# A change to a kernel

A Trainium2 kernel in Tile for eight cores. Each change is traced through the code before it is run; then its result is given, and at the end why.

## The inputs

From the reference program:

~~~python
D_MODEL = 2048
BATCH = 1
SEQ = 512
DEPTH = 2
CHUNK = 64
N_MEM = 256
N_A_LAYERS = DEPTH // 2
N_B_LAYERS = DEPTH - N_A_LAYERS
D_RNN = 3 * D_MODEL // 4
RNN_BLOCK = 128
N_RNN_BLOCKS = D_RNN // RNN_BLOCK
CONV_WIDTH = 4
LRU_C = 8.0
SB_HEAD_DIM = 128
D_SB = 3 * D_MODEL // 4
N_SB_HEADS = D_SB // SB_HEAD_DIM
N_MEM_HEADS = 4
MEM_HEAD_DIM = 128
D_MEM = N_MEM_HEADS * MEM_HEAD_DIM
D_MIX = D_RNN + D_MEM
Q_BLOCK = 128
EPS = 1e-6
kernel_name = "yoco_rglru_stickbreaking_memory_trunk"
_drawn_inputs = setup_float32
def setup_float32(seed: int = 0) -> dict:
    key = jax.random.key(0)
    ks = jax.random.split(key, 24)
    f32 = jnp.float32
    def normal(k, shape, scale):
        return jax.random.normal(k, shape, f32) * scale
    def gain(k, shape):
        return 1.0 + 0.02 * jax.random.normal(k, shape, f32)
    a_pow = jax.random.uniform(ks[13], (N_A_LAYERS, D_RNN), f32, 0.9, 0.999)
    s = a_pow ** (1.0 / LRU_C)
    lru_lambda = jnp.log(s) - jnp.log1p(-s)
    return {
        "x": normal(ks[0], (BATCH, SEQ, D_MODEL), 1.0),
        "mem": normal(ks[1], (BATCH, N_MEM, D_MODEL), 1.0),
        "mem_norm": gain(ks[2], (D_MODEL,)),
        "w_mem_kv": normal(ks[3], (DEPTH, D_MODEL, 2 * D_MEM), D_MODEL ** -0.5),
        "norm_a": gain(ks[4], (N_A_LAYERS, D_MODEL)),
        "w_in_a": normal(ks[5], (N_A_LAYERS, D_MODEL, 2 * D_RNN + 2 * D_MEM), D_MODEL ** -0.5),
        "conv_w": normal(ks[6], (N_A_LAYERS, CONV_WIDTH, D_RNN), CONV_WIDTH ** -0.5),
        "conv_b": normal(ks[7], (N_A_LAYERS, D_RNN), 0.01),
        "w_rec_gate": normal(ks[8], (N_A_LAYERS, N_RNN_BLOCKS, RNN_BLOCK, RNN_BLOCK), RNN_BLOCK ** -0.5),
        "b_rec_gate": normal(ks[9], (N_A_LAYERS, D_RNN), 0.01),
        "w_in_gate": normal(ks[10], (N_A_LAYERS, N_RNN_BLOCKS, RNN_BLOCK, RNN_BLOCK), RNN_BLOCK ** -0.5),
        "b_in_gate": normal(ks[11], (N_A_LAYERS, D_RNN), 0.01),
        "lru_lambda": lru_lambda,
        "w_out_a": normal(ks[12], (N_A_LAYERS, D_MIX, D_MODEL), D_MIX ** -0.5),
        "kv_norm": gain(ks[14], (D_MODEL,)),
        "w_kv": normal(ks[15], (D_MODEL, 2 * D_SB), D_MODEL ** -0.5),
        "norm_b": gain(ks[16], (N_B_LAYERS, D_MODEL)),
        "w_in_b": normal(ks[17], (N_B_LAYERS, D_MODEL, 2 * D_SB + 2 * D_MEM), D_MODEL ** -0.5),
        "w_out_b": normal(ks[18], (N_B_LAYERS, D_SB + D_MEM, D_MODEL), (D_SB + D_MEM) ** -0.5),
        "final_norm": gain(ks[19], (D_MODEL,)),
    }
def setup_float32(seed=0):
    import zlib
    import numpy as np
    out = dict(_drawn_inputs(seed))
    spreads = {}
    factors = {'mem_norm': 8.0,
     'norm_a': 6.601,
     'b_rec_gate': 8.0,
     'b_in_gate': 8.0,
     'kv_norm': 8.0,
     'norm_b': 8.0,
     'final_norm': 2.916}
    for name, (base, spread) in spreads.items():
        noise = np.random.default_rng([zlib.crc32(name.encode()), seed]).standard_normal(out[name].shape)
        drawn = base * np.exp(spread * noise) if base else spread * noise
        out[name] = __import__('jax').numpy.asarray(drawn.astype(out[name].dtype))
    for name, factor in factors.items():
        out[name] = (out[name] * factor).astype(out[name].dtype)
    return out
def setup_inputs():
    return {k: jnp.asarray(v).astype(jnp.bfloat16) for k, v in setup_float32(0).items()}
~~~

## The kernel

This version passes the check below.

~~~python
import ml_dtypes
import numpy as np
import concourse.bass as bass
import concourse.tile as tile
from concourse import mybir
BF = mybir.dt.bfloat16
F32 = mybir.dt.float32
H = mybir.dt.float16
ALU = mybir.AluOpType
AF = mybir.ActivationFunctionType
AX = mybir.AxisListType
D = 2048
EPS = 1e-6
SCALE = 128 ** -0.5
ALL8 = ("core_a", "core_b", "hbm")
CH = [(0, 256), (256, 256)]
GRP = [[0, 1], [2], [3]]
def input_shard_spec():
    return {
        "w_mem_kv": ("core_a", None, ("core_b", "hbm")),
        "w_out_a": (None, None, ALL8),
        "w_out_b": (None, None, ALL8),
        "final_norm": (ALL8,),
    }
def kernel(tc, ins, outs):
    nc = tc.nc
    with (
        tc.sbuf_pool(name="per", bufs=1) as per,
        tc.sbuf_pool(name="wk", bufs=2) as wk,
        tc.psum_pool(name="ps", bufs=2) as ps,
    ):
        E = mybir.EngineType
        with tc.manual_schedule(engines={E.PE, E.Activation, E.DVE, E.Pool, E.SP}):
            body(tc, nc, ins, outs[0], per, wk, ps)
def run(g):
    for _ in g:
        pass
class Weaver:
    def __init__(self):
        self.bgs = []
    def spawn(self, g):
        self.bgs.append([g, 0])
    def step(self, b):
        if callable(b[1]):
            assert b[1]()
            b[1] = 0
        n = next(b[0], None)
        if n is None:
            self.bgs.remove(b)
            return False
        b[1] = n if callable(n) else b[1] + n
        return True
    def tick(self, w):
        for b in list(self.bgs):
            if callable(b[1]):
                if not b[1]():
                    continue
                b[1] = 0
            b[1] -= w
            while not callable(b[1]) and b[1] <= 0 and self.step(b):
                pass
    def join(self, g):
        for b in list(self.bgs):
            if b[0] is g:
                while self.step(b):
                    pass
    def main(self, g):
        for w in g:
            self.tick(w)
def hook(g, n, fn):
    for i, w in enumerate(g):
        yield w
        if i + 1 == n:
            fn()
def body(tc, nc, ins, out, per, wk, ps):
    V, S, G, PE = nc.vector, nc.scalar, nc.gpsimd, nc.tensor
    def P(shape, dt, name):
        return per.tile(shape, dt, name=name)
    def acc(name):
        return ps.tile([128, 2, 256], F32, name=name, tag="acc", bufs=2)
    def misc(shape, dt, name):
        return ps.tile(shape, dt, name=name, tag="misc", bufs=2)
    def obank(name):
        return ps.tile([128, 2, 128], F32, name=name, tag="oo", bufs=2)
    def tp(shape, name, dt=H):
        return ps.tile(shape, dt, name=name, tag="tp", bufs=2)
    pid = nc.sync.partition_id()
    hi = pid // 6
    off_x = nc.sync.snap(pid * 256 + hi * 1536)
    off_g = nc.sync.snap(pid * 256 + hi * 512 + 1536)
    off_k = nc.sync.snap(pid % 6 * 256)
    off_v = nc.sync.snap(off_k + 1536)
    off_b = nc.sync.snap(pid % 6 * 2)
    off_d = nc.sync.snap(pid * 256)
    off_s = nc.sync.snap(pid * 128)
    par = PE.snap(PE.partition_id() % 2)
    eye = np.eye(128, dtype=np.float32)
    later = np.where(np.arange(128)[None, :] >= np.arange(128)[:, None], -1e20, 0.0)
    cbt = nc.inline_tensor(np.concatenate([eye, later], axis=1).astype(ml_dtypes.bfloat16), "cbt")
    sel = np.zeros((8, 128, 4), np.float32)
    for r in range(8):
        rec = 1.0 if r < 6 else 0.0
        sel[r, :, 0] = -rec / 16.0
        sel[r, :, 1] = (1.0 - rec) * 0.5
        sel[r, :, 2] = rec * -0.5
    selt = nc.inline_tensor(sel.reshape(1024, 4), "selt")
    consts = P([128, 256], BF, "consts")
    zeros = P([128, 256], BF, "zeros")
    V.memset(zeros[:], 0.0)
    warmed = []
    def warm(n):
        warmed.append(n)
        w = misc([128, 256], F32, f"warm{len(warmed)}")
        for _ in range(n):
            PE.matmul(w[:], lhsT=zeros[:, 0:128], rhs=zeros[:], start=True, stop=True)
    S.dma_start(out=consts[:], in_=cbt[:, :])
    ident, nmask = consts[:, 0:128], consts[:, 128:256]
    selc = P([128, 4], F32, "selc")
    def nat(name):
        return wk.tile([128, D], BF, name=name, tag="nat", bufs=4)
    def W(name):
        return P([128, 16, 256], BF, name)
    def kview(ap):
        return ap.rearrange("(k p) n -> p k n", p=128)
    last = []
    def load(dst, src):
        i = nc.sync.dma_start(out=dst, in_=src)
        if len(last) >= 4:
            tc.add_manual_dep(i.ins, last[-4].ins.name,
                              mybir.DependencyInfo(mybir.DependencyClass.Sync, mybir.DependencyReason.DATA),
                              reason="keep the DMA queues short")
        last.append(i)
    def load_w(w, view, step=4):
        for k in range(0, 16, step):
            load(w[:, k:k + step, :], view[:, k:k + step, :])
    def load_t(t, view):
        for j in range(2):
            load(t[:, 1024 * j:1024 * j + 1024], view[:, 1024 * j:1024 * j + 1024])
    xf, mf = ins["x"][0], ins["mem"][0]
    wmk = wk.tile([128, 16, 256], BF, name="wmk", tag="wmk", bufs=1)
    wax, wag, woa = W("wax"), W("wag"), W("woa")
    raw = {n: W(n) for n in ("wkk", "wkv", "wbq", "wbg")}
    wkk, wkv, wbq, wbg = (raw[n][:].bitcast(H) for n in ("wkk", "wkv", "wbq", "wbg"))
    xo = P([128, 4, 256], BF, "xo")
    wri = P([128, 2, 2, 128], BF, "wri")
    fg = P([128, 256], BF, "fg")
    pt = P([32, 128], BF, "pt")
    ptb = P([48, 128], BF, "ptb")
    own = wk.tile([128, D], BF, name="own", tag="tr")
    ssq = P([128, 2], F32, "ssq")
    dmp = wk.tile([128, D], BF, name="dmp", tag="tr")
    def gain_rows(dst, n):
        v = ins[n][0] if len(ins[n].shape) == 2 else ins[n][:]
        S.dma_start(out=dst, in_=v.rearrange("(k p) -> k p", p=128))
    gain_rows(pt[16:32, :], "mem_norm")
    gain_rows(pt[0:16, :], "norm_a")
    mt = [nat(f"mt{i}") for i in range(2)]
    xt = [nat(f"xt{i}") for i in range(2)]
    wmv = kview(ins["w_mem_kv"][0])
    wia = kview(ins["w_in_a"][0])
    load(mt[0][:, 0:1024], mf[0:128, 0:1024])
    load(mt[1][:, 0:1024], mf[128:256, 0:1024])
    load(own[0:64, :], xf[bass.ds(nc.sync.snap(pid * 64), 64), :])
    load(own[64:96, :], mf[bass.ds(nc.sync.snap(pid * 32), 32), :])
    load(mt[0][:, 1024:2048], mf[0:128, 1024:2048])
    load(mt[1][:, 1024:2048], mf[128:256, 1024:2048])
    S.activation(dmp[0:96, 0:1024], own[0:96, 0:1024], AF.Square, accum_out=ssq[0:96, 0:1])
    off_ks = S.snap(S.partition_id() % 6 * 256)
    for u in range(2):
        S.dma_start(out=ptb[32 + 4 * u:36 + 4 * u, :], in_=ins["conv_w"][0, :, bass.ds(off_ks + 128 * u, 128)])
    row = 40
    for n in ["conv_b", "b_rec_gate", "b_in_gate", "lru_lambda"]:
        S.dma_start(out=ptb[row:row + 2, :],
                    in_=ins[n][0, bass.ds(off_ks, 256)].rearrange("(u p) -> u p", u=2))
        row += 2
    gain_rows(ptb[0:16, :], "kv_norm")
    gain_rows(ptb[16:32, :], "norm_b")
    load_w(wmk, wmv)
    for i in range(2):
        load_t(xt[i], xf[128 * i:128 * i + 128, :])
    load_w(wax, wia[:, :, bass.ds(off_x, 256)])
    nc.sync.dma_start(out=selc[:], in_=selt[bass.ds(off_s, 128), :])
    nc.sync.dma_start(out=wri[:, 0], in_=ins["w_rec_gate"][0, bass.ds(off_b, 2)].rearrange("u p n -> p u n"))
    nc.sync.dma_start(out=wri[:, 1], in_=ins["w_in_gate"][0, bass.ds(off_b, 2)].rearrange("u p n -> p u n"))
    for i in range(2, 4):
        xt.append(nat(f"xt{i}"))
        load_t(xt[i], xf[128 * i:128 * i + 128, :])
    load_w(wag, wia[:, :, bass.ds(off_g, 256)])
    kvv = kview(ins["w_kv"][:, :])
    wib = kview(ins["w_in_b"][0])
    load_w(raw["wkk"], kvv[:, :, bass.ds(off_k, 256)])
    load_w(woa, kview(ins["w_out_a"][0]))
    load(xo[:], xf[:, bass.ds(off_d, 256)].rearrange("(a p) n -> p a n", p=128))
    load_w(raw["wbq"], wib[:, :, bass.ds(off_x, 256)])
    load_w(raw["wkv"], kvv[:, :, bass.ds(off_v, 256)])
    load_w(raw["wbg"], wib[:, :, bass.ds(off_g, 256)])
    load(fg[:], ins["final_norm"][:].partition_broadcast(128))
    identh = P([128, 128], H, "identh")
    ident32 = P([128, 128], F32, "ident32")
    ones32 = P([128, 128], F32, "ones32")
    ones1 = P([128, 1], BF, "ones1")
    mhalf = P([128, 2], F32, "mhalf")
    V.memset(ones32[:], 1.0)
    V.memset(ones1[:], 1.0)
    V.memset(mhalf[:], -0.5)
    V.tensor_copy(out=ident32[:], in_=ident)
    V.tensor_copy(out=identh[:], in_=ident)
    GA, GM, GK, GB, CW, CB, BR, LAM = 0, 16, 32, 48, 64, 72, 74, 78
    prm = P([128, 128], F32, "prm")
    def gains():
        t = tp([128, 32], "prm_ps", BF)
        PE.transpose(t[:], pt[:], ident[0:32, 0:32])
        V.tensor_copy(out=prm[:, 0:32], in_=t[:])
    hb = P([128, 4], F32, "hb")
    lam = prm[:, LAM:LAM + 2]
    la1, la2, sp = P([128, 2], F32, "la1"), P([128, 2], F32, "la2"), P([128, 2], F32, "sp")
    c1, c2 = P([128, 2], F32, "c1"), P([128, 2], F32, "c2")
    cdg = P([128, 8, 128], BF, "cdg")
    def lru_params():
        t = tp([128, 48], "prm_ps2", BF)
        PE.transpose(t[:], ptb[:], ident[0:48, 0:48])
        V.tensor_copy(out=prm[:, 32:80], in_=t[:])
        S.activation(la1[:], lam, AF.Abs)
        S.activation(la2[:], la1[:], AF.Exp, scale=-1.0)
        S.activation(la1[:], la2[:], AF.Ln, bias=1.0)
        S.activation(la2[:], la2[:], AF.Tanh)
        V.tensor_scalar(hb[:], prm[:, BR:BR + 4], 0.5, None, op0=ALU.mult)
        V.tensor_scalar(sp[:], lam, -1.0, 0.0, op0=ALU.mult, op1=ALU.max)
        for i in range(8):
            V.tensor_scalar(cdg[:, i, :], ident, prm[:, CW + i:CW + i + 1], None, op0=ALU.mult)
        V.tensor_add(sp[:], sp[:], la1[:])
        V.tensor_scalar(c1[:], sp[:], -8.0, None, op0=ALU.mult)
        V.tensor_scalar(c2[:], sp[:], -4.0, None, op0=ALU.mult)
    kvall = P([128, 8, 512], H, "kvall")
    yall = [P([128, 8, 2 * n], H, f"yall{c}") for c, (_, n) in enumerate(CH)]
    hall = [P([128, 8, 2 * n + 2 * (n // 128)], H, f"hall{c}") for c, (_, n) in enumerate(CH)]
    rall = P([128, 8, 96], F32, "rall")
    shared = [rall, kvall] + yall + hall
    def half(t, g):
        f = t[:].rearrange("p r n -> p (r n)")
        w = t.shape[1] * t.shape[2] // 2
        return f[:, w * g:w * g + w].rearrange("p (r n) -> p r n", r=8)
    ydst = [yall[0][:], half(yall[1], 0), half(yall[1], 1)]
    fdst = [hall[0][:], half(hall[1], 0), half(hall[1], 1)]
    def split(dst, src):
        d = dst.rearrange("p (t s) -> p t s", s=2)
        V.tensor_scalar(d[:, :, 0], src, 1.0 / D, None, op0=ALU.mult)
        V.scalar_tensor_tensor(d[:, :, 1], src, 1.0 / D, d[:, :, 0], op0=ALU.mult, op1=ALU.subtract)
    def rstd_of(ssq, n, name, scale=1.0):
        ms = wk.tile([128, 2], F32, name=f"ms_{name}", tag="ms")
        rs = P([128, 2], F32, f"rs_{name}")
        V.tensor_scalar(ms[:, 0:n], ssq, scale, EPS, op0=ALU.mult, op1=ALU.add)
        G.tensor_tensor(rs[:, 0:n], ms[:, 0:n], mhalf[:, 0:n], op=ALU.pow)
        return rs
    def rows(rs, nt, name):
        dg = wk.tile([128, 2, 128], F32, name=f"dg{name}", tag="sq")
        rp = misc([128, 256], F32, f"rp{name}")
        for t in range(nt):
            V.tensor_scalar(dg[:, t, :], ident32[:], rs[:, t:t + 1], None, op0=ALU.mult)
            PE.matmul(rp[:, 128 * t:128 * t + 128], lhsT=ones32[:], rhs=dg[:, t, :], start=True, stop=True)
        R = wk.tile([128, 256], F32, name=f"R{name}", tag="R")
        S.activation(R[:, 0:128 * nt], rp[:, 0:128 * nt], AF.Copy)
        return R
    def transposes(tiles, gain, dst, name):
        for k0 in range(0, 16, 4):
            t = ps.tile([128, 4, 256], BF, name=f"tp_{name}{k0}", tag="oo" if k0 % 8 and name != "x1" else "tp", bufs=2)
            for k in range(4):
                for i in range(2):
                    PE.transpose(t[:, k, 128 * i:128 * i + 128],
                                 tiles[i][:, 128 * (k0 + k):128 * (k0 + k) + 128], ident)
                yield 1
            for k in range(4):
                gcol = prm[:, gain + k0 + k:gain + k0 + k + 1]
                if k0 % 8:
                    S.activation(dst[:, k0 + k, :], t[:, k, :], AF.Copy, scale=gcol)
                else:
                    V.tensor_scalar(dst[:, k0 + k, :], t[:, k, :], gcol, None, op0=ALU.mult)
    def proj(a, w, src, n):
        for u in range(2):
            for k in range(16):
                PE.matmul(a[:, u, 0:n], lhsT=w[:, k, 128 * u:128 * u + 128], rhs=src(k),
                          start=(k == 0), stop=(k == 15))
                yield 1
    def mem_scores(qs, layer, name, tag):
        sc = []
        for u in range(2):
            s = ps.tile([128, 2, 256], F32, name=f"ms_{name}{u}", tag=tag, bufs=2)
            for t in range(2):
                PE.matmul(s[:, t, :], lhsT=qs[u][:, 128 * t:128 * t + 128],
                          rhs=kvall[:, bass.ds(par + 4 * layer, 1), 256 * u:256 * u + 256].rearrange("p a n -> p (a n)"),
                          start=True, stop=True)
            mx = wk.tile([128, 2], F32, name=f"mx_{name}{u}", tag="mx")
            V.tensor_reduce(mx[:], s[:], axis=AX.X, op=ALU.max)
            V.tensor_scalar(mx[:], mx[:], -SCALE, None, op0=ALU.mult)
            sc.append((s, mx))
        return sc
    def mem_exp(smx, name):
        s, mx = smx
        p = wk.tile([128, 2, 256], H, name=f"p_{name}", tag="p")
        l = wk.tile([128, 2], F32, name=f"l_{name}", tag="l")
        for t in range(2):
            S.activation(p[:, t, :], s[:, t, :], AF.Exp, bias=mx[:, t:t + 1], scale=SCALE, accum_out=l[:, t:t + 1])
        return p, l
    def mem_norm(p, l):
        V.reciprocal(l[:], l[:])
        for t in range(2):
            V.tensor_scalar(p[:, t, :], p[:, t, :], l[:, t:t + 1], None, op0=ALU.mult)
    def mem_flip(p, name):
        pT = tp([128, 2, 256], f"pT_{name}")
        for t in range(2):
            for m in range(2):
                PE.transpose(pT[:, m, 128 * t:128 * t + 128], p[:, t, 128 * m:128 * m + 128], identh)
        pTs = wk.tile([128, 2, 256], H, name=f"pTs_{name}", tag="pTs")
        V.tensor_copy(out=pTs[:], in_=pT[:])
        return pTs
    with tc.collective(
        replica_groups=[list(range(8))], shared_outs=[t[:] for t in shared], sems=6 + 2 * len(GRP)
    ) as cc:
        free = list(cc.sems)
        def gather(dst, src):
            s = free.pop(0)
            inc = cc.remote_dma_broadcast_einops(dst, src, remote_sem=s, repeat="R p f -> S p R f")
            return lambda: cc.wait_inc(s, inc, acquire=[dst])
        mT = wk.tile([128, 16, 256], H, name="mT", tag="uT")
        V.scalar_tensor_tensor(dmp[0:96, 1024:D], own[0:96, 1024:D], 1.0, own[0:96, 1024:D],
                               op0=ALU.mult, op1=ALU.mult, accum_out=ssq[0:96, 1:2])
        ms0, rs0 = P([128, 1], F32, "ms0"), P([128, 1], F32, "rs0")
        V.tensor_add(ms0[0:96, :], ssq[0:96, 0:1], ssq[0:96, 1:2])
        V.tensor_scalar(ms0[0:96, :], ms0[0:96, :], 1.0 / D, EPS, op0=ALU.mult, op1=ALU.add)
        G.tensor_tensor(rs0[0:96, :], ms0[0:96, :], mhalf[0:96, 0:1], op=ALU.pow)
        dg0 = P([128, 96], F32, "dg0")
        rp0 = misc([128, 96], F32, "rp0")
        rown = P([128, 96], F32, "rown")
        uTs = [None, None]
        W_ = Weaver()
        def x_in(c):
            uTs[c] = wk.tile([128, 16, 256], H, name=f"uT{c}", tag="uT")
            yield from transposes(xt[2 * c:2 * c + 2], GA, uTs[c], f"x{c}")
        warm(30)
        trm = transposes(mt, GM, mT, "m")
        for _ in range(4):
            next(trm)
        gains()
        for _ in range(4):
            next(trm)
        V.tensor_scalar(dg0[0:96, :], ident32[0:96, 0:96], rs0[0:96, :], None, op0=ALU.mult)
        PE.matmul(rp0[:], lhsT=ones32[0:96, :], rhs=dg0[0:96, :], start=True, stop=True)
        V.tensor_copy(out=rown[:], in_=rp0[:])
        got_r = gather(rall[:], rown[:])
        run(trm)
        lru_params()
        am = acc("am")
        W_.spawn(x_in0 := x_in(0))
        W_.main(proj(am, wmk, lambda k: mT[:, k, :], 256))
        W_.join(x_in0)
        got_r()
        def rx(c):
            return rall[:, 4 * c:4 * c + 4, 0:64]
        def byrow(t):
            return t.rearrange("p (a b) -> p a b", b=64)
        kvo = P([128, 512], H, "kvo")
        for u in range(2):
            V.tensor_mul(kvo[:, 256 * u:256 * u + 256].rearrange("p (a b) -> p a b", b=32),
                         am[:, u, :].rearrange("p (a b) -> p a b", b=32), rall[:, :, 64:96])
        wob = wk.tile([128, 16, 256], BF, name="wob", tag="wmk", bufs=1)
        load_w(wob, kview(ins["w_out_b"][0]))
        got_kv = gather(kvall[:], kvo[:])
        vms = P([128, 2, 2, 2, 128], H, "vms")
        def mem_values(layer):
            t = tp([128, 2, 2, 128], f"vt{layer}")
            for u in range(2):
                for m in range(2):
                    PE.transpose(t[:, u, m, :],
                                 kvall[:, bass.ds(par + 4 * layer + 2, 1), 256 * u + 128 * m:256 * u + 128 * m + 128]
                                 .rearrange("p a n -> p (a n)"), identh)
            V.tensor_scalar(vms[:, layer], t[:], selc[:, 1:2], None, op0=ALU.mult)
        xh = P([128, 2, 3 + 512], H, "xh")
        V.memset(xh[:, :, 0:3], 0.0)
        hprev = [None, None]
        ctx = [dict() for _ in CH]
        def a_x(c):
            t0, n = CH[c]
            ax = acc(f"ax{c}")
            yield from proj(ax, wax, lambda k: uTs[c][:, k, :], n)
            for u in range(2):
                V.tensor_mul(byrow(xh[:, u, 3 + t0:3 + t0 + n]), byrow(ax[:, u, :]), rx(c))
        def a_g(c):
            t0, n = CH[c]
            d = ctx[c]
            ag = acc(f"ag{c}")
            yield from proj(ag, wag, lambda k: uTs[c][:, k, :], n)
            gr = wk.tile([128, 2, 256], F32, name=f"gra{c}", tag="gr")
            for u in range(2):
                V.tensor_mul(byrow(gr[:, u, :]), byrow(ag[:, u, :]), rx(c))
            d["gr"] = d["gra"] = gr
        def a_chain(c):
            t0, n = CH[c]
            d = ctx[c]
            if c == 0:
                got_kv()
            yield 5
            xc = wk.tile([128, 2, 256], H, name=f"xc{c}", tag="xc")
            for u in range(2):
                cv = misc([128, 256], F32, f"cv{c}{u}")
                for w in range(4):
                    PE.matmul(cv[:], lhsT=cdg[:, 4 * u + w, :], rhs=xh[:, u, t0 + w:t0 + w + n],
                              start=(w == 0), stop=(w == 3))
                V.tensor_scalar(xc[:, u, :], cv[:], prm[:, CB + u:CB + u + 1], None, op0=ALU.add)
            yield 5
            tr = wk.tile([128, 2, 2, 256], F32, name=f"tr{c}", tag="tr")
            for u in range(2):
                gt = misc([128, 2, 256], F32, f"gt{c}{u}")
                for q in range(2):
                    PE.matmul(gt[:, q, :], lhsT=wri[:, q, u, :], rhs=xc[:, u, :], start=True, stop=True)
                for q in range(2):
                    S.activation(tr[:, q, u, :], gt[:, q, :], AF.Tanh, bias=hb[:, 2 * q + u:2 * q + u + 1], scale=0.5)
            if c == 0:
                mem_values(0)
            qs = [xh[:, u, 3 + t0:3 + t0 + n] for u in range(2)]
            sc = mem_scores(qs, 0, f"a{c}", "oo")
            aa = wk.tile([128, 2, 256], F32, name=f"aa{c}", tag="aa")
            a2 = wk.tile([128, 2, 256], F32, name=f"a2{c}", tag="a2")
            th = wk.tile([128, 2, 256], F32, name=f"th{c}", tag="th")
            for u in range(2):
                S.activation(aa[:, u, :], tr[:, 0, u, :], AF.Exp, bias=c2[:, u:u + 1], scale=c2[:, u:u + 1])
                S.activation(th[:, u, :], tr[:, 0, u, :], AF.Tanh, bias=c2[:, u:u + 1], scale=c2[:, u:u + 1])
            ix = tr[:, 1]
            V.scalar_tensor_tensor(ix, tr[:, 1], 1.0, xc[:], op0=ALU.add, op1=ALU.mult)
            pl = [mem_exp(sc[u], f"a{c}{u}") for u in range(2)]
            yield 16
            V.tensor_mul(a2[:], aa[:], aa[:])
            V.scalar_tensor_tensor(a2[:], a2[:], 1.0, th[:], op0=ALU.add, op1=ALU.mult)
            for u in range(2):
                mem_norm(*pl[u])
            yield 16
            pT = [mem_flip(pl[u][0], f"a{c}{u}") for u in range(2)]
            if c == 1:
                yield lambda: "got_h" in ctx[0]
            yield lambda: d.get("gr") is not None
            gr = d["gr"]
            tg = wk.tile([128, 2, 256], F32, name=f"tg{c}", tag="tg")
            S.activation(tg[:], gr[:], AF.Tanh, scale=0.5)
            S.activation(a2[:], a2[:], AF.Sqrt, scale=selc[:, 0:1])
            V.scalar_tensor_tensor(tg[:], tg[:], 1.0, gr[:], op0=ALU.add, op1=ALU.mult)
            yield 4
            V.tensor_mul(ix, ix, a2[:])
            om = misc([128, 2, 256], F32, f"om{c}")
            for u in range(2):
                for m in range(2):
                    PE.matmul(om[:, u, :], lhsT=vms[:, 0, u, m, :], rhs=pT[u][:, m, :], start=(m == 0), stop=(m == 1))
            hh = ix
            for u in range(2):
                init = 0.0 if c == 0 else hprev[u]
                V.tensor_tensor_scan(hh[:, u, :], aa[:, u, :], tr[:, 1, u, :], init, op0=ALU.mult, op1=ALU.add)
                hprev[u] = hh[:, u, n - 1:n]
            yy = wk.tile([128, 2, 256], H, name=f"yy{c}", tag="yy")
            V.tensor_add(th[:], om[:], hh[:])
            V.tensor_mul(yy[:], th[:], tg[:])
            d["got_y"] = gather(yall[c][:], yy[:].rearrange("p u n -> p (u n)"))
        hms = []
        def out_a(c):
            t0, n = CH[c]
            nt = n // 128
            ah = acc(f"ah{c}")
            for j in range(2):
                for t in range(nt):
                    PE.matmul(ah[:, j, 128 * t:128 * t + 128], lhsT=xo[:, t0 // 128 + t, 128 * j:128 * j + 128],
                              rhs=ident, start=(t == 0), stop=False)
                for k in range(16):
                    r, u = k // 2, k % 2
                    PE.matmul(ah[:, j, :], lhsT=woa[:, k, 128 * j:128 * j + 128],
                              rhs=yall[c][:, r, n * u:n * u + n], start=False, stop=(k == 15))
                    yield 1
            hm = P([128, 2 * n + 2 * nt], H, f"hm{c}")
            sq = wk.tile([128, 2, 256], BF, name=f"sq{c}", tag="sq")
            S.activation(sq[:], ah[:], AF.Square)
            V.tensor_copy(out=hm[:, 0:2 * n], in_=ah[:].rearrange("p u n -> p (u n)"))
            pss = misc([128, 2], F32, f"pss{c}")
            for t in range(nt):
                for j in range(2):
                    PE.matmul(pss[:, t:t + 1], lhsT=sq[:, j, 128 * t:128 * t + 128], rhs=ones1[:],
                              start=(j == 0), stop=(j == 1))
            split(hm[:, 2 * n:], pss[:, 0:nt])
            ctx[c]["got_h"] = gather(hall[c][:], hm[:])
            hms.append(hm)
        kT = P([128, 2, 512], H, "kT")
        vv = [P([128, 256], H, f"vv{j}") for j in range(4)]
        def fold(n, w, col, eng, ks=range(16)):
            for k in ks:
                eng.tensor_scalar(w[:, k, :], raw[n][:, k, :], prm[:, col + k:col + k + 1], None, op0=ALU.mult)
        def hk(c):
            n = CH[c][1]
            return lambda k: hall[c][:, k // 2, n * (k % 2):n * (k % 2) + n]
        def b_rows(c):
            n = CH[c][1]
            d = ctx[c]
            ss = wk.tile([128, 2], F32, name=f"ss{c}", tag="ss")
            V.tensor_reduce(ss[:], hall[c][:, :, 2 * n:].rearrange("p r (t s) -> p t r s", s=2), axis=AX.XY, op=ALU.add)
            rs = rstd_of(ss[:], 2, f"b{c}")
            d["R"] = rows(rs, 2, f"b{c}")
            vsc = wk.tile([128, 2], F32, name=f"vsc{c}", tag="vsc")
            V.tensor_scalar(vsc[:], rs[:], selc[:, 2:3], None, op0=ALU.mult)
            d["vsc"] = vsc
        def b_k(c):
            t0, n = CH[c]
            d = ctx[c]
            ak = acc(f"ak{c}")
            yield from hook(proj(ak, wkk, hk(c), n), 20, lambda: b_rows(c))
            for u in range(2):
                V.tensor_mul(kT[:, u, t0:t0 + n], ak[:, u, :], d["R"][:])
        def b_q(c):
            t0, n = CH[c]
            d = ctx[c]
            qT = d["qT"] = wk.tile([128, 2, 256], H, name=f"qT{c}", tag="qT")
            aq = acc(f"aq{c}")
            yield from proj(aq, wbq, hk(c), n)
            for u in range(2):
                V.tensor_mul(qT[:, u, :], aq[:, u, :], d["R"][:])
        def b_v(c):
            t0, n = CH[c]
            d = ctx[c]
            for t in range(n // 128):
                av = acc(f"av{c}{t}")
                for k in range(16):
                    PE.matmul(av[:, 0, :], lhsT=hk(c)(k)[:, 128 * t:128 * t + 128], rhs=wkv[:, k, :],
                              start=(k == 0), stop=(k == 15))
                    yield 1
                S.activation(vv[t0 // 128 + t][:], av[:, 0, :], AF.Copy, scale=d["vsc"][:, t:t + 1])
            d["v"] = True
        def b_g(c):
            t0, n = CH[c]
            d = ctx[c]
            ag = acc(f"bg{c}")
            yield from proj(ag, wbg, hk(c), n)
            gr = wk.tile([128, 2, 256], F32, name=f"gr{c}", tag="gr")
            for u in range(2):
                V.tensor_mul(gr[:, u, :], ag[:, u, :], d["R"][:])
            tg = wk.tile([128, 2, 256], F32, name=f"tgb{c}", tag="tg")
            S.activation(tg[:], gr[:], AF.Tanh, scale=0.5)
            V.scalar_tensor_tensor(gr[:], tg[:], 1.0, gr[:], op0=ALU.add, op1=ALU.mult)
            d["gr"] = gr
        def stick_z(c, t, u):
            d = ctx[c]
            i = CH[c][0] // 128 + t
            nk = 128 * (i + 1)
            z = misc([128, 512], F32, f"z{c}{u}{t}")
            PE.matmul(z[:, 0:nk], lhsT=d["qT"][:, u, 128 * t:128 * t + 128], rhs=kT[:, u, 0:nk], start=True, stop=False)
            PE.matmul(z[:, nk - 128:nk], lhsT=ident, rhs=nmask, start=False, stop=True)
            kp = wk.tile([128, 512], F32, name=f"kp{c}{u}{t}", tag="a2")
            S.activation(kp[:, 0:nk], z[:, 0:nk], AF.Sigmoid, scale=-SCALE)
            return kp
        def stick_w(c, t, u, kp):
            i = CH[c][0] // 128 + t
            nk = 128 * (i + 1)
            sc = wk.tile([128, 513], F32, name=f"sc{c}{u}{t}", tag="th")
            V.memset(sc[:, nk:nk + 1], 1.0)
            V.tensor_tensor_scan(sc[:, nk - 1::-1], kp[:, nk - 1::-1], kp[:, nk - 1::-1], 1.0,
                                 op0=ALU.mult, op1=ALU.min)
            wq = wk.tile([128, 512], H, name=f"wq{c}{u}{t}", tag="sq")
            V.scalar_tensor_tensor(wq[:, 0:nk], kp[:, 0:nk], 1.0, sc[:, 1:nk + 1], op0=ALU.subtract, op1=ALU.mult)
            return wq
        def stick_t(c, t, u, wq):
            i = CH[c][0] // 128 + t
            wt = tp([128, 4, 128], f"wt{c}{u}{t}")
            for j in range(i + 1):
                PE.transpose(wt[:, j, :], wq[:, 128 * j:128 * j + 128], identh)
            ws = wk.tile([128, 4, 128], H, name=f"ws{c}{u}{t}", tag="xc")
            S.activation(ws[:, 0:i + 1, :], wt[:, 0:i + 1, :], AF.Copy)
            return ws
        def stick_pv(c, t, u, ws, pTs):
            d = ctx[c]
            i = CH[c][0] // 128 + t
            if u == 0:
                d[f"oo{t}"] = obank(f"oo{c}{t}")
            oo = d[f"oo{t}"]
            for m in range(2):
                PE.matmul(oo[:, u, :], lhsT=vms[:, 1, u, m, :], rhs=pTs[u][:, m, 128 * t:128 * t + 128],
                          start=(m == 0), stop=False)
            for j in range(i + 1):
                PE.matmul(oo[:, u, :], lhsT=vv[j][:, 128 * u:128 * u + 128], rhs=ws[:, j, :],
                          start=False, stop=(j == i))
        sent = []
        def send_y(c, t, yy, off, last_t):
            d = ctx[c]
            if c == 1:
                yy, off = wk.tile([128, 2, 128], H, name=f"yb{t + 2}", tag="yyt"), 0
            V.tensor_mul(yy[:, :, off:off + 128], d[f"oo{t}"][:], d["gr"][:, :, 128 * t:128 * t + 128])
            if last_t:
                g = len(sent)
                sent.append(gather(ydst[g], yy[:].rearrange("p u n -> p (u n)")))
        def b_chain(c, wait_v):
            d = ctx[c]
            items = [(t, u) for t in range(2) for u in range(2)]
            yield 6
            sc = mem_scores([d["qT"][:, u, :] for u in range(2)], 1, f"b{c}", "misc")
            pl = [mem_exp(sc[u], f"b{c}{u}") for u in range(2)]
            yield 14
            for u in range(2):
                mem_norm(*pl[u])
            yield 4
            pTs = [mem_flip(pl[u][0], f"b{c}{u}") for u in range(2)]
            yield 2
            kp = {0: stick_z(c, *items[0])}
            yield 4
            yy = wk.tile([128, 2, 256], H, name="yb0", tag="yy") if c == 0 else None
            for i, (t, u) in enumerate(items):
                if i + 1 < 4:
                    kp[i + 1] = stick_z(c, *items[i + 1])
                wq = stick_w(c, t, u, kp[i])
                yield 8 + 2 * c
                if i == 3:
                    yield lambda: d["gr"] is not d["gra"]
                    send_y(c, 0, yy, 0, c == 1)
                ws = stick_t(c, t, u, wq)
                yield 4
                if i == 0:
                    yield lambda: "v" in d
                stick_pv(c, t, u, ws, pTs)
            send_y(c, 1, yy, 128, True)
        def out_b(g):
            sent[g]()
            ts = GRP[g]
            nt = len(ts)
            n = 128 * nt
            src = ydst[g]
            fm = P([128, 258 * nt], H, f"fm{g}")
            sf = wk.tile([128, 2], F32, name=f"sfl{g}", tag="l")
            for a, t in enumerate(ts):
                c = t // 2
                off = 128 * (t % 2)
                ab = acc(f"ab{t}")
                for j in range(2):
                    PE.matmul(ab[:, 0, 128 * j:128 * j + 128], lhsT=hms[c][:, 256 * j + off:256 * j + off + 128],
                              rhs=ident, start=(j == 0), stop=False)
                for k in range(16):
                    r, u = k // 2, k % 2
                    PE.matmul(ab[:, 0, :], lhsT=src[:, r, n * u + 128 * a:n * u + 128 * a + 128], rhs=wob[:, k, :],
                              start=False, stop=(k == 15))
                    yield 1
                sq = wk.tile([128, 256], BF, name=f"sqf{g}{t}", tag="sqf")
                S.activation(sq[:], ab[:, 0, :], AF.Square, accum_out=sf[:, a:a + 1])
                V.tensor_mul(fm[:, 256 * a:256 * a + 256], ab[:, 0, :], fg[:])
            split(fm[:, 256 * nt:], sf[:, 0:nt])
            ctx[0][f"got_f{g}"] = gather(fdst[g], fm[:])
        def final(g):
            ctx[0][f"got_f{g}"]()
            ts = GRP[g]
            nt = len(ts)
            hc = fdst[g]
            ss = wk.tile([128, 2], F32, name=f"sf{g}", tag="ss")
            V.tensor_reduce(ss[:, 0:nt], hc[:, :, 256 * nt:].rearrange("p r (t s) -> p t r s", s=2), axis=AX.XY, op=ALU.add)
            rs = rstd_of(ss[:, 0:nt], nt, f"f{g}")
            for a, t in enumerate(ts):
                ot = wk.tile([128, 8, 256], BF, name=f"ot{t}", tag="nat", bufs=4)
                for e in range(2):
                    o, i = ot[:, 4 * e:4 * e + 4, :], hc[:, 4 * e:4 * e + 4, 256 * a:256 * a + 256]
                    if e:
                        S.activation(o, i, AF.Copy, scale=rs[:, a:a + 1])
                    else:
                        V.tensor_scalar(o, i, rs[:, a:a + 1], None, op0=ALU.mult)
                    nc.sync.dma_start(out=out[0, 128 * t:128 * t + 128, 1024 * e:1024 * e + 1024],
                                      in_=o.rearrange("p r n -> p (r n)"))
        def do(fn):
            fn()
            yield 0
        def folding(n, w, col, step=1, act=0):
            for k in range(16):
                if k < act:
                    S.activation(w[:, k, :], raw[n][:, k, :], AF.Copy, scale=prm[:, col + k:col + k + 1])
                else:
                    fold(n, w, col, V, [k])
                yield step
        W_.spawn(x_in1 := x_in(1))
        W_.main(a_x(0))
        W_.join(x_in1)
        A0, A1 = a_chain(0), a_chain(1)
        W_.spawn(A0)
        W_.main(a_g(0))
        W_.main(a_x(1))
        W_.spawn(A1)
        fK = folding("wkk", wkk, GK, 2, 8)
        W_.spawn(fK)
        W_.main(a_g(1))
        W_.join(A0)
        ctx[0]["got_y"]()
        W_.main(out_a(0))
        W_.join(A1)
        W_.join(fK)
        mem_values(1)
        fQ = folding("wbq", wbq, GB, 0, 8)
        run(fQ)
        ctx[0]["got_h"]()
        W_.main(b_k(0))
        W_.main(b_q(0))
        B0, B1 = b_chain(0, None), b_chain(1, None)
        W_.spawn(B0)
        ctx[1]["got_y"]()
        fV = folding("wkv", wkv, GK, 2, 8)
        W_.spawn(fV)
        W_.main(out_a(1))
        W_.join(fV)
        fG = folding("wbg", wbg, GB, 2, 8)
        W_.spawn(fG)
        W_.main(b_v(0))
        W_.join(fG)
        W_.main(b_g(0))
        ctx[1]["got_h"]()
        W_.main(b_k(1))
        W_.main(b_q(1))
        W_.join(B0)
        W_.spawn(B1)
        W_.main(b_v(1))
        W_.main(out_b(0))
        W_.main(b_g(1))
        W_.join(B1)
        final(0)
        for g in range(1, 3):
            run(out_b(g))
        for g in range(1, 3):
            final(g)
~~~

## The check

Each version is built for the chip and then run in the instruction-level simulator with its race detector on. The run must end, and the outputs must be finite and agree with the reference within bounds. A version can fail by a data race, a semaphore race, a deadlock, NaN or inf, wrong values, a read of memory that it has not written, or a refusal by the build. The simulator fills memory that was never written with NaN and refuses most reads of bytes that still belong to an earlier tile. Tile gives a tile its slot at its first write; tiles of one tag take their slots in the order in which the code first writes them, while other ready work may be reordered; a deadlock over slots is found when the kernel is built.

## Change 1, to the kernel above

~~~diff
--- before.py
+++ after.py
@@ -145,47 +145,43 @@
     wri = P([128, 2, 2, 128], BF, "wri")
     fg = P([128, 256], BF, "fg")
     pt = P([32, 128], BF, "pt")
-    ptb = P([48, 128], BF, "ptb")
+    ptb = P([32, 128], BF, "ptb")
+    ptc = P([16, 128], BF, "ptc")
     own = wk.tile([128, D], BF, name="own", tag="tr")
     ssq = P([128, 2], F32, "ssq")
     dmp = wk.tile([128, D], BF, name="dmp", tag="tr")
     def gain_rows(dst, n):
         v = ins[n][0] if len(ins[n].shape) == 2 else ins[n][:]
         S.dma_start(out=dst, in_=v.rearrange("(k p) -> k p", p=128))
+    gain_rows(pt[0:16, :], "norm_a")
     gain_rows(pt[16:32, :], "mem_norm")
-    gain_rows(pt[0:16, :], "norm_a")
     mt = [nat(f"mt{i}") for i in range(2)]
-    xt = [nat(f"xt{i}") for i in range(2)]
     wmv = kview(ins["w_mem_kv"][0])
     wia = kview(ins["w_in_a"][0])
-    load(mt[0][:, 0:1024], mf[0:128, 0:1024])
-    load(mt[1][:, 0:1024], mf[128:256, 0:1024])
-    load(own[0:64, :], xf[bass.ds(nc.sync.snap(pid * 64), 64), :])
-    load(own[64:96, :], mf[bass.ds(nc.sync.snap(pid * 32), 32), :])
-    load(mt[0][:, 1024:2048], mf[0:128, 1024:2048])
-    load(mt[1][:, 1024:2048], mf[128:256, 1024:2048])
-    S.activation(dmp[0:96, 0:1024], own[0:96, 0:1024], AF.Square, accum_out=ssq[0:96, 0:1])
-    off_ks = S.snap(S.partition_id() % 6 * 256)
+    off_r = nc.sync.snap(pid * 32)
+    for c in range(2):
+        load(own[32 * c:32 * c + 32, :], xf[bass.ds(off_r + 256 * c, 32), :])
+    load(own[64:96, :], mf[bass.ds(off_r, 32), :])
+    for j in range(2):
+        for i in range(2):
+            load(mt[i][:, 1024 * j:1024 * j + 1024], mf[128 * i:128 * i + 128, 1024 * j:1024 * j + 1024])
+    off_ks = G.snap(G.partition_id() % 6 * 256)
     for u in range(2):
-        S.dma_start(out=ptb[32 + 4 * u:36 + 4 * u, :], in_=ins["conv_w"][0, :, bass.ds(off_ks + 128 * u, 128)])
-    row = 40
+        G.dma_start(out=ptc[4 * u:4 * u + 4, :], in_=ins["conv_w"][0, :, bass.ds(off_ks + 128 * u, 128)])
+    row = 8
     for n in ["conv_b", "b_rec_gate", "b_in_gate", "lru_lambda"]:
-        S.dma_start(out=ptb[row:row + 2, :],
+        G.dma_start(out=ptc[row:row + 2, :],
                     in_=ins[n][0, bass.ds(off_ks, 256)].rearrange("(u p) -> u p", u=2))
         row += 2
-    gain_rows(ptb[0:16, :], "kv_norm")
-    gain_rows(ptb[16:32, :], "norm_b")
+    S.activation(dmp[0:96, 0:1024], own[0:96, 0:1024], AF.Square, accum_out=ssq[0:96, 0:1])
     load_w(wmk, wmv)
-    for i in range(2):
-        load_t(xt[i], xf[128 * i:128 * i + 128, :])
     load_w(wax, wia[:, :, bass.ds(off_x, 256)])
     nc.sync.dma_start(out=selc[:], in_=selt[bass.ds(off_s, 128), :])
     nc.sync.dma_start(out=wri[:, 0], in_=ins["w_rec_gate"][0, bass.ds(off_b, 2)].rearrange("u p n -> p u n"))
     nc.sync.dma_start(out=wri[:, 1], in_=ins["w_in_gate"][0, bass.ds(off_b, 2)].rearrange("u p n -> p u n"))
-    for i in range(2, 4):
-        xt.append(nat(f"xt{i}"))
-        load_t(xt[i], xf[128 * i:128 * i + 128, :])
     load_w(wag, wia[:, :, bass.ds(off_g, 256)])
+    load(ptb[0:16, :], ins["kv_norm"][:].rearrange("(k p) -> k p", p=128))
+    load(ptb[16:32, :], ins["norm_b"][0].rearrange("(k p) -> k p", p=128))
     kvv = kview(ins["w_kv"][:, :])
     wib = kview(ins["w_in_b"][0])
     load_w(raw["wkk"], kvv[:, :, bass.ds(off_k, 256)])
@@ -216,10 +212,14 @@
     la1, la2, sp = P([128, 2], F32, "la1"), P([128, 2], F32, "la2"), P([128, 2], F32, "sp")
     c1, c2 = P([128, 2], F32, "c1"), P([128, 2], F32, "c2")
     cdg = P([128, 8, 128], BF, "cdg")
+    def b_gains():
+        t = tp([128, 32], "prm_ps3", BF)
+        PE.transpose(t[:], ptb[:], ident[0:32, 0:32])
+        V.tensor_copy(out=prm[:, 32:64], in_=t[:])
     def lru_params():
-        t = tp([128, 48], "prm_ps2", BF)
-        PE.transpose(t[:], ptb[:], ident[0:48, 0:48])
-        V.tensor_copy(out=prm[:, 32:80], in_=t[:])
+        t = tp([128, 16], "prm_ps2", BF)
+        PE.transpose(t[:], ptc[:], ident[0:16, 0:16])
+        V.tensor_copy(out=prm[:, 64:80], in_=t[:])
         S.activation(la1[:], lam, AF.Abs)
         S.activation(la2[:], la1[:], AF.Exp, scale=-1.0)
         S.activation(la1[:], la2[:], AF.Ln, bias=1.0)
@@ -314,14 +314,14 @@
         V.tensor_copy(out=pTs[:], in_=pT[:])
         return pTs
     with tc.collective(
-        replica_groups=[list(range(8))], shared_outs=[t[:] for t in shared], sems=6 + 2 * len(GRP)
+        replica_groups=[list(range(8))], shared_outs=[t[:] for t in shared], sems=8 + 2 * len(GRP)
     ) as cc:
         free = list(cc.sems)
         def gather(dst, src):
             s = free.pop(0)
             inc = cc.remote_dma_broadcast_einops(dst, src, remote_sem=s, repeat="R p f -> S p R f")
             return lambda: cc.wait_inc(s, inc, acquire=[dst])
-        mT = wk.tile([128, 16, 256], H, name="mT", tag="uT")
+        mT = wk.tile([128, 16, 256], H, name="mT", tag="uT", bufs=1)
         V.scalar_tensor_tensor(dmp[0:96, 1024:D], own[0:96, 1024:D], 1.0, own[0:96, 1024:D],
                                op0=ALU.mult, op1=ALU.mult, accum_out=ssq[0:96, 1:2])
         ms0, rs0 = P([128, 1], F32, "ms0"), P([128, 1], F32, "rs0")
@@ -331,16 +331,22 @@
         dg0 = P([128, 96], F32, "dg0")
         rp0 = misc([128, 96], F32, "rp0")
         rown = P([128, 96], F32, "rown")
-        uTs = [None, None]
         W_ = Weaver()
-        def x_in(c):
-            uTs[c] = wk.tile([128, 16, 256], H, name=f"uT{c}", tag="uT")
-            yield from transposes(xt[2 * c:2 * c + 2], GA, uTs[c], f"x{c}")
-        warm(30)
+        xs = P([128, 2, 16, 32], H, "xs")
+        warm(22)
+        gains()
+        xtp = ps.tile([128, 16, 64], BF, name="xtp", tag="oo", bufs=2)
+        for k in range(16):
+            PE.transpose(xtp[:, k, :], own[0:64, 128 * k:128 * k + 128], ident[0:64, 0:64])
+        for c in range(2):
+            V.tensor_tensor(xs[:, c], xtp[:, :, 32 * c:32 * c + 32],
+                            prm[:, GA:GA + 16].unsqueeze(2).to_broadcast([128, 16, 32]), op=ALU.mult)
+        got_x = [gather(yall[c][:], xs[:, c].rearrange("p k n -> p (k n)")) for c in range(2)]
+        def uT(c):
+            return lambda k: yall[c][:].rearrange("p r (k n) -> p r k n", k=16)[:, :, k, :]
         trm = transposes(mt, GM, mT, "m")
         for _ in range(4):
             next(trm)
-        gains()
         for _ in range(4):
             next(trm)
         V.tensor_scalar(dg0[0:96, :], ident32[0:96, 0:96], rs0[0:96, :], None, op0=ALU.mult)
@@ -348,22 +354,26 @@
         V.tensor_copy(out=rown[:], in_=rp0[:])
         got_r = gather(rall[:], rown[:])
         run(trm)
+        am = acc("am")
+        run(proj(am, wmk, lambda k: mT[:, k, :], 256))
         lru_params()
-        am = acc("am")
-        W_.spawn(x_in0 := x_in(0))
-        W_.main(proj(am, wmk, lambda k: mT[:, k, :], 256))
-        W_.join(x_in0)
+        got_x[0]()
         got_r()
         def rx(c):
-            return rall[:, 4 * c:4 * c + 4, 0:64]
+            return rall[:, :, 32 * c:32 * c + 32]
         def byrow(t):
-            return t.rearrange("p (a b) -> p a b", b=64)
+            return t.rearrange("p (a b) -> p a b", b=32)
         kvo = P([128, 512], H, "kvo")
         for u in range(2):
             V.tensor_mul(kvo[:, 256 * u:256 * u + 256].rearrange("p (a b) -> p a b", b=32),
                          am[:, u, :].rearrange("p (a b) -> p a b", b=32), rall[:, :, 64:96])
         wob = wk.tile([128, 16, 256], BF, name="wob", tag="wmk", bufs=1)
-        load_w(wob, kview(ins["w_out_b"][0]))
+        def load_wob(after):
+            first = len(last)
+            load_w(wob, kview(ins["w_out_b"][0]))
+            tc.add_manual_dep(last[first].ins, after.ins.name,
+                              mybir.DependencyInfo(mybir.DependencyClass.Sync, mybir.DependencyReason.DATA),
+                              reason="after the exchange of h")
         got_kv = gather(kvall[:], kvo[:])
         vms = P([128, 2, 2, 2, 128], H, "vms")
         def mem_values(layer):
@@ -381,14 +391,14 @@
         def a_x(c):
             t0, n = CH[c]
             ax = acc(f"ax{c}")
-            yield from proj(ax, wax, lambda k: uTs[c][:, k, :], n)
+            yield from proj(ax, wax, uT(c), n)
             for u in range(2):
                 V.tensor_mul(byrow(xh[:, u, 3 + t0:3 + t0 + n]), byrow(ax[:, u, :]), rx(c))
         def a_g(c):
             t0, n = CH[c]
             d = ctx[c]
             ag = acc(f"ag{c}")
-            yield from proj(ag, wag, lambda k: uTs[c][:, k, :], n)
+            yield from proj(ag, wag, uT(c), n)
             gr = wk.tile([128, 2, 256], F32, name=f"gra{c}", tag="gr")
             for u in range(2):
                 V.tensor_mul(byrow(gr[:, u, :]), byrow(ag[:, u, :]), rx(c))
@@ -434,8 +444,6 @@
                 mem_norm(*pl[u])
             yield 16
             pT = [mem_flip(pl[u][0], f"a{c}{u}") for u in range(2)]
-            if c == 1:
-                yield lambda: "got_h" in ctx[0]
             yield lambda: d.get("gr") is not None
             gr = d["gr"]
             tg = wk.tile([128, 2, 256], F32, name=f"tg{c}", tag="tg")
@@ -456,6 +464,8 @@
             yy = wk.tile([128, 2, 256], H, name=f"yy{c}", tag="yy")
             V.tensor_add(th[:], om[:], hh[:])
             V.tensor_mul(yy[:], th[:], tg[:])
+            if c == 1:
+                yield lambda: "got_h" in ctx[0]
             d["got_y"] = gather(yall[c][:], yy[:].rearrange("p u n -> p (u n)"))
         hms = []
         def out_a(c):
@@ -507,7 +517,9 @@
             ak = acc(f"ak{c}")
             yield from hook(proj(ak, wkk, hk(c), n), 20, lambda: b_rows(c))
             for u in range(2):
-                V.tensor_mul(kT[:, u, t0:t0 + n], ak[:, u, :], d["R"][:])
+                i = V.tensor_mul(kT[:, u, t0:t0 + n], ak[:, u, :], d["R"][:])
+            if c == 0:
+                load_wob(i)
         def b_q(c):
             t0, n = CH[c]
             d = ctx[c]
@@ -670,12 +682,12 @@
                 else:
                     fold(n, w, col, V, [k])
                 yield step
-        W_.spawn(x_in1 := x_in(1))
         W_.main(a_x(0))
-        W_.join(x_in1)
         A0, A1 = a_chain(0), a_chain(1)
         W_.spawn(A0)
         W_.main(a_g(0))
+        b_gains()
+        got_x[1]()
         W_.main(a_x(1))
         W_.spawn(A1)
         fK = folding("wkk", wkk, GK, 2, 8)
~~~

### Trace

1. Hunks in order.
 - Parameters: `ptb` shrinks to 32 rows, and a new `ptc` holds 16 rows fed from the Pool queue.
 - Loads: `xt` goes away. `own` now takes x rows `off_r + 256*c` plus 32 mem rows. The `kv_norm` and `norm_b` rows go through `load`.
 - Parameter transposes: `b_gains` fills prm 32:64, and `lru_params` fills prm 64:80.
 - Collective: `sems` goes from 12 to 14, and `mT` gets bufs=1.
 - x exchange: `x_in` is replaced by `xtp` (tag "oo"), `xs`, two gathers into `yall[0]` and `yall[1]`, and `uT(c)` reading them.
 - Row scales: `rx` and `byrow` use blocks of 32.
 - `wob` loads later, behind an instruction of `b_k(0)`.
 - In `a_chain`, the `got_h` gate moves to just before the y gather.
 - Tail: `x_in1` is removed; `b_gains()` and `got_x[1]()` are added.

2. Do the parameter columns still match? `ptc` rows 0-3 and 4-7 hold conv_w, giving columns 64..71 (CW=64). The row counter starts at 8: conv_b goes to 72 (CB), b_rec_gate to 74 (BR), b_in_gate to 76, lru_lambda to 78 (LAM). The last row written is 15, so all 16 are written. `ptb` rows 0-15 reach 32..47 (GK) and rows 16-31 reach 48..63 (GB). `pt` keeps norm_a at 0 and mem_norm at 16. `b_gains()` is traced before `fK`, the first user of GK. The columns agree.

3. Does the row ordering survive? Core r loads tokens 256c+32r to 256c+32r+31 into `own[32c:32c+32]`, and mem rows 32r onward into 64:96. For r=0, c=0 that is tokens 0..31; for r=3, c=1 it is 352..383; for r=7, c=1 it is 480..511. `rall[:, r, 32c:32c+32]` holds the matching rstd, and `byrow` gives [128,8,32], the same shape as `rx(c)`. The order is consistent.

4. Are the `xtp` and `xs` operands legal? `xtp` is 16*64 bf16 = 2048 bytes, one bank. Each transpose takes a [64,128] input to [128,64], with even counts and aligned starts, so the pairwise 2-byte writes described in the Trainium skill's page on PSUM land correctly. The vector multiply has one PSUM input and one SBUF broadcast of prm, so the single-PSUM-input rule holds. `gains()` precedes it, so prm 0:32 is written. `xs[:, c]` flattens to 512 columns, equal to the last dimension of `yall[c]`. Here `rhs` is [128,8,32] against an output of [128,256]: 256 elements on each side. The Trainium skill does not say how the builder compares those dimensions, so nothing rests on that.

5. Do the semaphores suffice? The gathers are x0, x1, r, kv (4), y0, y1, h0, h1 (8), three y groups (11) and three f (14). `sems=8 + 2*3` is 14, and each gather pops its own. No two gathers share one semaphore.

6. Does the moved gate trip the weaver? A1 starts with `a_g(1)`, which gives 32 ticks. Its delays before the `gr` test are 5+5+16+16 = 42, so it reaches that test about ten ticks into `out_a(0)`, when `d["gr"]` is set. A0 spends 46 ticks and ends inside `a_x(1)`, so `hprev` is set before A1's scan. A1 then parks on `"got_h" in ctx[0]`. That key is set after `out_a(0)`'s last yield, so `W_.join(A1)` finds the assertion true. y0 is sent before `out_a(0)` needs it, and `om1` needs no later message, so no cycle appears.

7. Are slots and the late `wob` sound? `own` and `dmp` occupy the two "tr" slots. The transposes and both square sums are traced before `tr0` and `tr1` are written. `wob` takes the `wmk` slot after `proj(am, wmk, ...)`. Its first DMA waits for the kT multiply, which needs no `wob`, and `out_b(0)` is its first reader. Dropping one 8 KiB `uT` buffer outweighs the 2 KiB `xs`. That part is closed.

8. `yall` now carries two messages within layer A. Who guarantees that x is no longer needed when y arrives? The first write is `got_x = [gather(yall[c][:], xs...)`. The readers are `proj(ax, wax, uT(c), n)` and `proj(ag, wag, uT(c), n)`. The second write is `d["got_y"] = gather(yall[c][:], yy...)`, and it lands in the `yall` of all eight cores. On one core the gather is traced after `a_g(0)`, because of `yield lambda: d.get("gr") is not None`. That covers the sender's own reads only.

9. Take sender A and slower receiver B, c=0. A's y0 needs from B: x0, r and kv, and x1 too, since A0's last PE work is traced behind the first matmuls of `a_x(1)`. B issues x0, x1 and r early, and kv before `W_.main(a_x(0))`. None of these comes after B's 32 matmuls of `a_g(0)`, which still read `yall[0]`. So A may finish `a_g(0)` and `a_chain(0)` and broadcast y0 into B's `yall[0][:, A, :]` while B's PE streams `uT(0)` from those columns. No printed wait carries B's end of reading to A. The Trainium skill's architecture page says that engines run in parallel and synchronise only through semaphores, and that unsynchronised access to one memory is a real hazard.

10. Does the moved gate cover c=1? A's y1 follows A's h0, which needs y0 from B. B's y0 is issued around tick 46, within `a_x(1)`, and it depends on nothing in `a_g(1)`. B's reads of `yall[1]` in the rest of `a_x(1)` and in `a_g(1)` are unordered against A's y1 as well.

11. Were the older reuses ordered otherwise? The layer-B y into `ydst[0]` needs h0 from every core, and each h0 is computed from that core's reads of `yall[0]`. f0 needs every core's y group 0, which depends on its k, q, v and gate reads of `hall[0]`. Those messages carry the release; the new reuse has no such message. Whether `remote_dma_broadcast_einops` itself waits for a fresh readiness signal from each peer before every send is not in the printed lines. The one semaphore per gather, with a wait only on arrival, shows none.

12. Weighing: columns, tokens, semaphores, slots and the weaver all close. The reuse of `yall[0]` and then `yall[1]` stays open across cores, with y0 against `a_g(0)` met first. The values would probably survive near-lockstep cores, but the race detector should report the unordered remote write. The forecast is a data race, with doubt left for a readiness handshake inside the collective.

Verdict before the run: it fails with a data race (chance of passing: 45 in 100).

### Result

The version failed with a data race.

~~~text
concourse.bass_interp.WorkerRaceCondition: Worker process crashed during simulation: 1 (exit code 1), 2 (exit code 1), 3 (exit code 1), 4 (exit code 1), 5 (exit code 1), 6 (exit code 1), 7 (exit code 1), 8 (exit code 1)
Worker 1 raised bass_rust.RaceCondition: Multi-core race on yall0_209: prior op issued by core 0, current op issued by core 2 (detected on core 0)
WRITE(yall0_209) without proper synchronization with prior op READ(yall0_209) which is core 0 PE instruction #347, but this WRITE is only synchronized with core 0 PE instructions through #209.
Prior Instruction I-510 :  PE Matmult out=[dt.float32@ag0_434_set+256:[[512, 128], [1, 256]]] in=[dt.float16@yall0_209_set:[[4096, 128], [512, 8], [1, 32]], dt.bfloat16@wag_116_set+128:[[4096, 128], [1, 128]]] start_tensor_calc=True stop_tensor_calc=False tile_size=(128, 128) tile_position=(0, 0) ldweights=False  layer=timed_kernel
Current Instruction I-585 :  PL RemoteDMABroadcastHostgenTriggerAnt wait:S[DVE_88]>=68 out=[dt.float16@yall0_209_set:[[4096, 128], [1, 4096]]] in=[dt.float16@yy0_582_set:[[512, 128], [1, 512]]] contiguous_bytes=1024 remote_sem=105 remote_sem_name=collective_4_88 local_sem_update=SyncUpdate(sync_type='semaphore', id=136, ant_name='DMAHOSTGEN1_88', update_mode='sem-add-imm', update_value=16, update_reg=None) src_stride_d=0 src_stride_i=262144 src_stride_j=0 dst_stride_s=1024 dst_stride_i=262144 dst_stride_j=0 dim_i=128 dim_j=1 dst_shared=False cce=0 cce_dtype=0 replica_group_size=8 port_peer_onl [cut]
Prior Instruction Traceback:
File "kernel.py", line 34, in kernel
body(tc, nc, ins, outs[0], per, wk, ps)
File "kernel.py", line 688, in body
W_.main(a_g(0))
File "kernel.py", line 68, in main
for w in g:
File "kernel.py", line 401, in a_g
yield from proj(ag, wag, uT(c), n)
File "kernel.py", line 281, in proj
PE.matmul(a
~~~

## Trying a fix

Step 9 found this fault: core 2's I-585 broadcasts yy0 into yall0_209 while core 0's PE #347 in a_g(0) still reads x there; the synchronization reaches only #209. Step 10 is the same slip in yall[1]. Landing x in hall[c] cures both.

~~~diff
--- before.py
+++ after.py
@@ -243,4 +243,5 @@
     ydst = [yall[0][:], half(yall[1], 0), half(yall[1], 1)]
     fdst = [hall[0][:], half(hall[1], 0), half(hall[1], 1)]
+    xdst = [t[:].rearrange("p r n -> p (r n)")[:, 0:4096].rearrange("p (r n) -> p r n", r=8) for t in hall]
     def split(dst, src):
         d = dst.rearrange("p (t s) -> p t s", s=2)
@@ -342,7 +343,7 @@
             V.tensor_tensor(xs[:, c], xtp[:, :, 32 * c:32 * c + 32],
                             prm[:, GA:GA + 16].unsqueeze(2).to_broadcast([128, 16, 32]), op=ALU.mult)
-        got_x = [gather(yall[c][:], xs[:, c].rearrange("p k n -> p (k n)")) for c in range(2)]
+        got_x = [gather(xdst[c], xs[:, c].rearrange("p k n -> p (k n)")) for c in range(2)]
         def uT(c):
-            return lambda k: yall[c][:].rearrange("p r (k n) -> p r k n", k=16)[:, :, k, :]
+            return lambda k: xdst[c].rearrange("p r (k n) -> p r k n", k=16)[:, :, k, :]
         trm = transposes(mt, GM, mT, "m")
         for _ in range(4):
~~~

The next write to hall[c] is h, which needs y of that chunk from all eight cores. Each core's y needs its gr, hence the end of a_x(c) and a_g(c), so y carries the release. Each hall row group holds 8*516 = 4128 elements, and x takes 4096; no space or semaphore is added. The view has the form that half already gives. The remaining risk is a later fault that the early race hid. Chance of passing: 86 in 100.

The patched version passed the check.

The pass shows that with x in `hall[0]` and `hall[1]` the race detector reports nothing in this run; the patched version was not run on a chip. The patch cures the fault for both chunks: every write of h already waited for the y messages that now carry the release. It gives up no part of the change and adds no wait. Separate shared buffers for x would also do, at 16 KiB per partition, if the space is there.

## Why change 1 failed

The rule, from the message with the code: a remote write must be ordered after the receiver's reads of the contents that it overwrites. `cc.wait_inc(s, inc, acquire=[dst])` makes that receiver's own later reads and writes of `dst` wait; it tells no sender that a receiver has finished reading. Before the change x stayed in local `uT` tiles, so y0 overwrote nothing still in use.

On a chip harm is possible too, not only a checker's objection: no printed wait holds back y0, so a core lagging after its kv send could multiply y in place of x. How often that skew occurs is not run.

The trace in hindsight. Step 9 decided it, by listing what a sender's y0 needs from a receiver and finding nothing after `a_g(0)`. Step 11 left open whether the broadcast itself waits for peer readiness; the message settles that no such signal ordered this pair. Step 4 left the operand-shape comparison open; the program was built and ran to the race, so the build accepted it. The second fault, in step 10, y1 over x1 in `yall[1]`, is not in the message and is likely real. The patched version lacks it, because x1 sits in `hall[1]` and h1 needs every core's y1, which depends on that core's `a_g(1)`.

To carry over. When a change makes an eight-core exchange buffer carry an extra message, check for each later push that some message it depends on leaves every receiver only after that receiver's last read of the old contents.
